# A change to a kernel

A Trainium2 kernel in Tile. Each change is traced through the code before it is run; then its result is given, and at the end why.

## The inputs

From the reference program:

~~~python
D_MODEL = 1024
BATCH = 1
SEQ = 2048
DEPTH = 1
CHUNK = 64
D_MIX = 2 * D_MODEL
SSD_WIDTH = D_MIX // 2
SSD_HEAD_DIM = 64
SSD_HEADS = SSD_WIDTH // SSD_HEAD_DIM
SSD_GROUPS = 2
SSD_STATE = 128
SSD_CONV = 4
SSD_XBC = SSD_WIDTH + 2 * SSD_GROUPS * SSD_STATE
ML_WIDTH = D_MIX - SSD_WIDTH
ML_HEADS = 8
ML_HEAD_DIM = ML_WIDTH // ML_HEADS
ML_CONV = 4
IN_COLS = (SSD_WIDTH + SSD_XBC + SSD_HEADS) + (4 * ML_WIDTH + 2 * ML_HEADS)
MOE_GROUPS = 4
EXPERTS_PER_GROUP = 8
N_EXPERTS = MOE_GROUPS * EXPERTS_PER_GROUP
TOP_K = 2
D_EXPERT = D_MODEL // 2
EPS = 1e-6
STAB_INIT = -1e30
kernel_name = "hybrid_ssd_mlstm_hiermoe_block"
_drawn_inputs = setup_inputs
def setup_inputs(seed: int = 0) -> dict:
    key = jax.random.key(seed)
    ks = jax.random.split(key, 26)
    nrm = lambda k, s, sc: jax.random.normal(k, s, jnp.float32) * sc
    dt0 = jnp.exp(jax.random.uniform(ks[6], (DEPTH, SSD_HEADS), jnp.float32, math.log(1e-3), math.log(1e-1)))
    return {
        "x": jax.random.normal(ks[0], (BATCH, SEQ, D_MODEL), jnp.float32),
        "norm1_w": 1.0 + nrm(ks[1], (DEPTH, D_MODEL), 0.02),
        "w_in": nrm(ks[2], (DEPTH, D_MODEL, IN_COLS), D_MODEL ** -0.5),
        "ssd_conv_w": nrm(ks[3], (DEPTH, SSD_CONV, SSD_XBC), SSD_CONV ** -0.5),
        "ssd_conv_b": nrm(ks[4], (DEPTH, SSD_XBC), 0.02),
        "ssd_dt_bias": dt0 + jnp.log(-jnp.expm1(-dt0)),
        "ssd_a_log": jnp.log(jax.random.uniform(ks[5], (DEPTH, SSD_HEADS), jnp.float32, 1.0, 16.0)),
        "ssd_d": 1.0 + nrm(ks[7], (DEPTH, SSD_HEADS), 0.1),
        "ssd_norm_w": 1.0 + nrm(ks[8], (DEPTH, SSD_WIDTH), 0.02),
        "ml_conv_w": nrm(ks[9], (DEPTH, ML_CONV, 2 * ML_WIDTH), ML_CONV ** -0.5),
        "ml_conv_b": nrm(ks[10], (DEPTH, 2 * ML_WIDTH), 0.02),
        "ml_i_bias": nrm(ks[11], (DEPTH, ML_HEADS), 0.1),
        "ml_f_bias": 3.0 + 3.0 * jax.random.uniform(ks[12], (DEPTH, ML_HEADS), jnp.float32),
        "ml_norm_w": 1.0 + nrm(ks[13], (DEPTH, ML_WIDTH), 0.02),
        "w_out": nrm(ks[14], (DEPTH, D_MIX, D_MODEL), D_MIX ** -0.5),
        "norm2_w": 1.0 + nrm(ks[15], (DEPTH, D_MODEL), 0.02),
        "router_g_w": nrm(ks[16], (DEPTH, D_MODEL, MOE_GROUPS), D_MODEL ** -0.5),
        "router_g_b": nrm(ks[17], (DEPTH, MOE_GROUPS), 0.01),
        "router_e_w": nrm(ks[18], (DEPTH, D_MODEL, N_EXPERTS), D_MODEL ** -0.5),
        "router_e_b": nrm(ks[19], (DEPTH, N_EXPERTS), 0.01),
        "exp_w_gate": nrm(ks[20], (DEPTH, N_EXPERTS, D_MODEL, D_EXPERT), D_MODEL ** -0.5),
        "exp_w_up": nrm(ks[21], (DEPTH, N_EXPERTS, D_MODEL, D_EXPERT), D_MODEL ** -0.5),
        "exp_w_down": nrm(ks[22], (DEPTH, N_EXPERTS, D_EXPERT, D_MODEL), D_EXPERT ** -0.5),
        "norm_f_w": 1.0 + nrm(ks[23], (D_MODEL,), 0.02),
    }
def setup_inputs(seed=0):
    import zlib
    import numpy as np
    out = dict(_drawn_inputs(seed))
    spreads = {}
    factors = {'ssd_norm_w': 10.332,
     'ml_conv_b': 4.011,
     'ml_i_bias': 64.0,
     'ml_norm_w': 16.059,
     'router_g_b': 28.155,
     'router_e_b': 19.045,
     'norm_f_w': 8.469,
     'norm2_w': 4.923}
    for name, (base, spread) in spreads.items():
        noise = np.random.default_rng([zlib.crc32(name.encode()), seed]).standard_normal(out[name].shape)
        drawn = base * np.exp(spread * noise) if base else spread * noise
        out[name] = __import__('jax').numpy.asarray(drawn.astype(out[name].dtype))
    for name, factor in factors.items():
        out[name] = (out[name] * factor).astype(out[name].dtype)
    return out
~~~

## The kernel

This version passes the check below. Parts that the changes do not touch are left out, as marked.

~~~python
from contextlib import ExitStack
import concourse.bass as bass
import concourse.tile as tile
from concourse import mybir
from concourse._compat import with_exitstack
F32 = mybir.dt.float32
F32R = mybir.dt.float32r
I32 = mybir.dt.int32
U32 = mybir.dt.uint32
AF = mybir.ActivationFunctionType
OP = mybir.AluOpType
PSUM = bass.MemoryType.PSUM
DRAM = bass.MemoryType.DRAM
D = 1024
S = 2048
T = 512
NB = S // T
L = 128
NC = T // L
KD = D // 128
SH = 16
MH = 8
NE = 32
NG = 4
FE = 512
EPS = 1e-6
NEG = -1e30
Z0, X0, B0, DT0, Q0, K0, V0, O0, I0 = 0, 1024, 2048, 2560, 2576, 3600, 4624, 5648, 6672
KSCALE = 128 ** -0.5
def bc(ap, shape):
    return ap.to_broadcast(shape)
@with_exitstack
def hybrid_block_kernel(ctx, tc, x, norm1_w, w_in, ssd_conv_w, ssd_conv_b, ssd_dt_bias, ssd_a_log,
# ... lines 34 to 37 left out
    V, A, G, PE = nc.vector, nc.scalar, nc.gpsimd, nc.tensor
    dbg = dbg or {}
    consts = ctx.enter_context(tc.tile_pool(name="consts", bufs=1))
    dram = ctx.enter_context(tc.tile_pool(name="dram", bufs=1, space=DRAM))
    x1d = dram.tile([S, D], F32, name="x1d")
    yb = dram.tile([S, D], F32, name="yb")
    mx = ExitStack()
    pers = mx.enter_context(tc.tile_pool(name="pers", bufs=1))
    hp = mx.enter_context(tc.tile_pool(name="hp", bufs=2))
    ring = mx.enter_context(tc.tile_pool(name="ring", bufs=5))
    blk = mx.enter_context(tc.tile_pool(name="blk", bufs=1))
    gcol = mx.enter_context(tc.tile_pool(name="gcol", bufs=2))
    rt = mx.enter_context(tc.tile_pool(name="rt", bufs=1))
    wp = mx.enter_context(tc.tile_pool(name="wp", bufs=2))
    tmp = mx.enter_context(tc.tile_pool(name="tmp", bufs=2))
    ps_acc = mx.enter_context(tc.tile_pool(name="ps_acc", bufs=4, space=PSUM))
    ps_y = mx.enter_context(tc.tile_pool(name="ps_y", bufs=2, space=PSUM))
    ps_s = mx.enter_context(tc.tile_pool(name="ps_s", bufs=2, space=PSUM))
    def sc(shape, name):
        return ps_s.tile(shape, F32, name=name, tag="sc")
    it = tmp.tile([128, 128], I32, name="it", tag="ta")
    G.iota(it, pattern=[[1, 128]], base=0, channel_multiplier=-1)
    ident = consts.tile([128, 128], F32, name="ident")
    V.tensor_scalar(ident, it, 0.0, None, op0=OP.is_equal)
    tri = consts.tile([128, 128], F32, name="tri")
    V.tensor_scalar(tri, it, 0.0, None, op0=OP.is_ge)
    neg = consts.tile([128, 128], F32, name="neg")
    V.tensor_scalar(neg, tri, 1.0, -NEG, op0=OP.subtract, op1=OP.mult)
    ones = consts.tile([128, 128], F32, name="ones")
    V.memset(ones, 1.0)
    selA = consts.tile([128, 24], F32R, name="selA")
    V.tensor_tensor(selA[:, 0:16], ident[:, 0:16], ident[:, 32:48], op=OP.add)
    V.tensor_tensor(selA[:, 16:24], ident[:, 64:72], ident[:, 96:104], op=OP.add)
    selB = consts.tile([64, 8], F32R, name="selB")
    V.tensor_tensor(selB, ident[0:64, 0:8], ident[0:64, 32:40], op=OP.add)
    tris = consts.tile([128, 128], F32, name="tris")
    V.tensor_scalar(tris, it, 0.0, None, op0=OP.is_gt)
    eio = consts.tile([128, NE], F32, name="eio")
    G.iota(eio, pattern=[[1, NE]], base=0, channel_multiplier=0, allow_small_or_imprecise_dtypes=True)
    gio = consts.tile([128, NE], F32, name="gio")
    G.iota(gio, pattern=[[1, NG], [0, NE // NG]], base=0, channel_multiplier=0,
           allow_small_or_imprecise_dtypes=True)
    tio = consts.tile([128, S // 128], F32, name="tio")
    G.iota(tio, pattern=[[128, S // 128]], base=0, channel_multiplier=1, allow_small_or_imprecise_dtypes=True)
    lst = dram.tile([NE * S, 8], I32, name="lst")
    pad = tmp.tile([128, 32, 8], I32, name="pad", tag="th")
    G.memset(pad, 0)
    G.memset(pad[:, :, 0:3], S)
    G.dma_start(lst.rearrange("(p a b) w -> p a (b w)", p=128, b=32),
                bc(pad.rearrange("p b w -> p (b w)")[:, None, :], [128, NE * S // 128 // 32, 256]))
    ohs = consts.tile([128, NE], F32, name="ohs")
    V.memset(ohs, 0.0)
    cnt = consts.tile([1, NE], I32, name="cnt")
    pcol = consts.tile([128, 172], F32, name="pcol")
    gb = consts.tile([128, 32], F32, name="gb")
    coef = consts.tile([128, 24], F32, name="coef")
    dco = consts.tile([128, SH], F32, name="dco")
    wgh = consts.tile([128, KD, 32], F32R, name="wgh")
    wgl = consts.tile([128, KD, 32], F32R, name="wgl")
    wr = consts.tile([128, KD, 36], F32, name="wr")
    rb = consts.tile([128, 36], F32, name="rb")
    CW_S, CW_M, CB_S, CB_M, N1, NS, NM, N2 = 0, 48, 112, 124, 140, 148, 156, 164
    if True:
        rows = tmp.tile([128, 2, 128], F32, name="rows", tag="th")
        V.memset(rows, 0.0)
        def prow(at, src, n):
            r, j = at % 124, at // 124
            nc.sync.dma_start(rows[r:r + n, j, :], src)
# ... lines 106 to 118 left out
        V.tensor_scalar(pcol[:, NM:NM + 8], pcol[:, NM:NM + 8], 0.5, None, op0=OP.mult)
        def brow(dst, src):
            nc.sync.dma_start(dst, src.to_broadcast([128, src.shape[1]]))
        brow(gb[:, 0:16], ssd_dt_bias)
# ... lines 123 to 129 left out
        wgr = tmp.tile([128, KD, 32], F32, name="wgr", tag="cacc")
# ... lines 131 to 143 left out
    def rsqrt(pool, o, v, n):
        s = pool.tile([128, n], I32, name="rs_i", tag="rs_i", bufs=2)
        V.tensor_scalar(s, v.bitcast(I32), 1, None, op0=OP.arith_shift_right)
        V.tensor_scalar(s, s, -1.0, float(0x5F3759DF), op0=OP.mult, op1=OP.add)
        r = s.bitcast(F32)
        t = pool.tile([128, n], F32, name="rs_t", tag="rs_t", bufs=2)
        for i in range(3):
            V.tensor_tensor(t, r, r, op=OP.mult)
            V.scalar_tensor_tensor(t, t, -0.5, v, op0=OP.mult, op1=OP.mult)
            V.scalar_tensor_tensor(o, t, 1.5, r, op0=OP.add, op1=OP.mult)
            r = o
    hist = pers.tile([128, 28, 3], F32, name="hist")
    G.memset(hist, 0.0)
    st = pers.tile([128, 2, T], F32, name="st")
    G.memset(st, 0.0)
    cst = pers.tile([128, MH, 129], F32, name="cst")
    G.memset(cst, 0.0)
    mlast = pers.tile([8, 1], F32, name="mlast")
    V.memset(mlast, NEG)
    zro = tmp.tile([128, T], F32, name="zro", tag="th")
    V.memset(zro, 0.0)
    br1 = pers.tile([128, T], F32R, name="br1")
    V.tensor_copy(br1, zro)
    br2 = pers.tile([64, T], F32R, name="br2")
    V.tensor_copy(br2, zro[0:64])
    def split(hi, lo, src, w=None):
        if w is None:
            A.copy(hi, src)
            V.tensor_tensor(lo, src, hi.bitcast(F32), op=OP.subtract)
        else:
            A.activation(hi, src, AF.Copy, scale=w)
            V.scalar_tensor_tensor(lo, src, w, hi.bitcast(F32), op0=OP.mult, op1=OP.subtract)
    def wpieces(w, r0, nk, c0, scale=None):
        for kp in range(nk // 2):
            raw = wp.tile([128, 2, T], F32, name="raw", tag="raw")
            a = r0 + kp * 256
            nc.sync.dma_start(raw, w[a:a + 256, c0:c0 + T].rearrange("(k p) c -> p k c", p=128))
            for k in range(2):
                hi = wp.tile([128, T], F32R, name="whi", tag="whi", bufs=3)
                lo = wp.tile([128, T], F32R, name="wlo", tag="wlo", bufs=3)
                sw = None if scale is None else pcol[:, scale + 2 * kp + k:scale + 2 * kp + k + 1]
                split(hi, lo, raw[:, k, :], sw)
                yield 2 * kp + k, hi, lo
    def accs():
        return [ps_acc.tile([128, T], F32, name="acc", tag="acc") for _ in range(4)]
    def product(kind, w, r0, nk, c0, src, scale=None):
        acc = accs()
        for k, whi, wlo in wpieces(w, r0, nk, c0, scale):
# ... lines 192 to 202 left out
    def conv(ps, ct, dest):
        n, cw, c, b = (12, CW_S, ct, CB_S + ct) if ct < 12 else (16, CW_M, ct - 12, CB_M + ct - 12)
        w = [pcol[:, cw + k * n + c:cw + k * n + c + 1] for k in range(4)]
        raw = tmp.tile([128, T + 3], F32, name="craw", tag="craw")
# ... lines 207 to 209 left out
        a = tmp.tile([128, T], F32, name="cacc", tag="cacc")
        A.activation(a, ps, AF.Identity, bias=pcol[:, b:b + 1], scale=w[3])
        for k in range(3):
            V.scalar_tensor_tensor(a, raw[:, k:k + T], w[k], a, op0=OP.mult, op1=OP.add)
        t = tmp.tile([128, T], F32, name="cth", tag="th")
        A.activation(t, a, AF.Tanh)
        V.scalar_tensor_tensor(dest, t, 1.0, a, op0=OP.add, op1=OP.mult)
    def x_load(b):
        xt = []
        for i in range(4):
            xi = wp.tile([128, D], F32, name="xi", tag="xi")
            nc.sync.dma_start(xi, x[b * T + i * 128:b * T + i * 128 + 128, :])
            xt.append(xi)
        return xt
    def h_prep(xt):
        ssq = gcol.tile([128, 4], F32, name="ssq")
        rst = gcol.tile([128, 4], F32, name="rst")
        hs = [[hp.tile([128, 4, T], F32R, name=n, tag=n) for n in ("hh", "hl")] for q in range(2)]
        for i in range(4):
            junk = tmp.tile([128, T], F32, name="junk", tag="th")
            s2 = gcol.tile([128, 2], F32, name="s2", bufs=4)
            for n in range(2):
                A.activation(junk, xt[i][:, n * T:n * T + T], AF.Square, accum_out=s2[:, n:n + 1])
            V.tensor_tensor(ssq[:, i:i + 1], s2[:, 0:1], s2[:, 1:2], op=OP.add)
            V.tensor_scalar(ssq[:, i:i + 1], ssq[:, i:i + 1], 1.0 / D, EPS, op0=OP.mult, op1=OP.add)
            rsqrt(gcol, rst[:, i:i + 1], ssq[:, i:i + 1], 1)
            A.activation(xt[i], xt[i], AF.Copy, scale=rst[:, i:i + 1])
            for q in range(2):
                tp = sc([128, 4, 128], "tp")
                for k in range(4):
                    kk = 4 * q + k
                    PE.transpose(tp[:, k, :], xt[i][:, kk * 128:kk * 128 + 128], ident)
                hh, hl = (a[:, :, i * 128:i * 128 + 128] for a in hs[q])
                split(hh, hl, tp)
        return [(hs[k // 4][0][:, k % 4, :], hs[k // 4][1][:, k % 4, :]) for k in range(KD)]
    def gates1(hs):
        gp = ps_acc.tile([32, T], F32, name="gp", tag="acc")
        n = 0
        for k in range(KD):
            for w, s in ((wgh, 0), (wgh, 1), (wgl, 0)):
                PE.matmul(gp, w[:, k, :], hs[k][s], start=n == 0, stop=n == 3 * KD - 1)
                n += 1
        gs = tmp.tile([32, T], F32, name="gs", tag="cacc")
        A.copy(gs, gp)
        gt = sc([128, NC, 32], "gt")
        for c in range(NC):
            PE.transpose(gt[:, c, :], gs[:, c * L:c * L + L], ident[0:32, 0:32])
        gg = gcol.tile([128, NC, 32], F32, name="gg")
        V.tensor_tensor(gg, gt, bc(gb[:, None, :], [128, NC, 32]), op=OP.add)
        sa = rt.tile([128, NC, 24], F32, name="sa")
        V.tensor_copy(sa[:, :, 0:16], gg[:, :, 0:16])
        V.tensor_scalar(sa[:, :, 16:24], gg[:, :, 24:32], -1.0, None, op0=OP.mult)
        sy = rt.tile([128, NC, 24], F32, name="sy")
        V.scalar_tensor_tensor(sy, sa, -1.0, sa, op0=OP.mult, op1=OP.max)
        A.activation(sy, sy, AF.Exp, scale=-1.0)
        sd = rt.tile([128, NC, 24], F32, name="sd")
        V.tensor_scalar(sd, sy, 2.0, None, op0=OP.add)
        V.reciprocal(sd, sd)
        V.tensor_tensor(sy, sy, sd, op=OP.mult)
        V.tensor_tensor(sd, sy, sy, op=OP.mult)
        sq = rt.tile([128, NC, 24], F32, name="sq")
        V.tensor_scalar(sq, sd, 1.0 / 17, None, op0=OP.mult)
        for d in (15, 13, 11, 9, 7, 5, 3):
            V.scalar_tensor_tensor(sq, sq, 1.0 / d, sd, op0=OP.add, op1=OP.mult)
        V.scalar_tensor_tensor(sq, sq, 1.0, sy, op0=OP.add, op1=OP.mult)
        V.tensor_scalar(sa, sa, 0.0, None, op0=OP.max)
        dt = gcol.tile([128, NC, 24], F32, name="dt")
        V.scalar_tensor_tensor(dt, sq, 2.0, sa, op0=OP.mult, op1=OP.add)
        ad = gcol.tile([128, NC, 24], F32, name="ad")
        V.tensor_tensor(ad, dt, bc(coef[:, None, :], [128, NC, 24]), op=OP.mult)
        return gg, dt, ad
    def gates2(gg, dt, ad):
        cp = sc([128, 2, NC * 24], "cp")
        adf = ad.rearrange("p c h -> p (c h)")
        PE.matmul(cp[:, 0, :], tri, adf, start=True, stop=True)
        PE.matmul(cp[:, 1, :], ones, adf, start=True, stop=True)
        cs = gcol.tile([128, 2, NC, 24], F32, name="cs")
        V.tensor_copy(cs.rearrange("p t c h -> p t (c h)"), cp)
        cum, tot = cs[:, 0], cs[:, 1]
        eacs = gcol.tile([128, NC, SH], F32, name="eacs")
        A.activation(eacs, cum[:, :, 0:16], AF.Exp)
        etot = gcol.tile([128, NC, SH], F32, name="etot")
        A.activation(etot, tot[:, :, 0:16], AF.Exp)
        dec = gcol.tile([128, NC, SH], F32, name="dec")
        V.tensor_tensor(dec, tot[:, :, 0:16], cum[:, :, 0:16], op=OP.subtract)
        A.activation(dec, dec, AF.Exp)
        vs = gcol.tile([128, NC, MH], F32, name="vs")
        V.tensor_tensor(vs, gg[:, :, 16:24], cum[:, :, 16:24], op=OP.subtract)
        def to_rows(src, n, name):
            r = sc([n, T], name)
            for c in range(NC):
                PE.transpose(r[:, c * L:c * L + L], src[:, c, :], ident)
            return r
        def split_rows(dst, at, n, src):
            A.copy(dst[at:at + n], src)
            V.tensor_tensor(dst[at + 32:at + 32 + n], src, dst[at:at + n].bitcast(F32), op=OP.subtract)
        split_rows(br1, 0, 16, to_rows(cum[:, :, 0:16], 16, "ra"))
        lf = tmp.tile([8, T], F32, name="lf", tag="cacc")
        A.copy(lf, to_rows(ad[:, :, 16:24], 8, "rl"))
        mr = tmp.tile([8, T + 1], F32, name="mr", tag="craw")
        V.tensor_copy(mr[:, 0:1], mlast)
        V.tensor_tensor_scan(mr[:, 1:], lf, to_rows(gg[:, :, 16:24], 8, "ri"), mlast, op0=OP.add, op1=OP.max)
        V.tensor_copy(mlast, mr[:, T:T + 1])
        ur = tmp.tile([8, T], F32, name="ur", tag="cacc")
        V.tensor_tensor(ur, to_rows(cum[:, :, 16:24], 8, "rf"), mr[:, 1:], op=OP.subtract)
        ir = tmp.tile([8, T], F32, name="ir", tag="cacc")
        V.tensor_tensor(ir.rearrange("h (c l) -> h c l", l=L), ur.rearrange("h (c l) -> h c l", l=L),
                        bc(mr[:, 0:T:L, None], [8, NC, L]), op=OP.add)
        A.activation(ir, ir, AF.Exp)
        split_rows(br1, 64, 8, ur)
        split_rows(br2, 0, 8, ir)
        mc = sc([128, NC, MH], "mc")
        for c in range(NC):
            PE.transpose(mc[:, c, :], mr[:, 1 + c * L:1 + c * L + L], ident[0:8, 0:8])
        enm = gcol.tile([128, NC, MH], F32, name="enm")
        V.tensor_scalar(enm, mc, -1.0, 88.0, op0=OP.mult, op1=OP.min)
        A.activation(enm, enm, AF.Exp)
        return dt, cum, eacs, etot, dec, vs, enm
    def route(b, x1):
        sq = rt.tile([128, 4], F32, name="rsq")
        lg = rt.tile([128, 4, 40], F32, name="lg")
        V.memset(lg[:, :, 36:40], NEG)
        r2 = rt.tile([128, 4], F32, name="r2")
        for i in range(4):
            junk = tmp.tile([128, T], F32, name="junk", tag="th")
            s2 = gcol.tile([128, 2], F32, name="s2", bufs=4)
# ... lines 336 to 340 left out
        for i in range(4):
            pl = sc([128, 36], "pl")
            for q in range(2):
# ... lines 344 to 346 left out
                xT = tmp.tile([128, 4, 128], F32, name="xT", tag="m", bufs=3)
# ... lines 348 to 352 left out
        mx8 = rt.tile([128, 4, 8], F32, name="mx8")
        ix8 = rt.tile([128, 4, 8], U32, name="ix8")
# ... lines 355 to 357 left out
        gi = rt.tile([128, 4], F32, name="gi")
        V.tensor_copy(gi, ix8[:, :, 0])
        ge = rt.tile([128, 4, 4], F32, name="ge")
        V.tensor_tensor(ge, lg[:, :, 32:36], bc(mx8[:, :, 0:1], [128, 4, 4]), op=OP.subtract)
        A.activation(ge, ge, AF.Exp)
        pg = rt.tile([128, 4], F32, name="pg")
        V.tensor_reduce(pg, ge, axis=mybir.AxisListType.X, op=OP.add)
        V.reciprocal(pg, pg)
        em = rt.tile([128, 4, NE], F32, name="em")
# ... lines 367 to 372 left out
        ei = rt.tile([128, 4, 2], F32, name="ei")
        V.tensor_copy(ei, ix8[:, :, 0:2])
        gt = rt.tile([128, 4, 2], F32, name="gates")
        ex = rt.tile([128, 4], F32, name="ex")
        V.tensor_tensor(ex, mx8[:, :, 1], mx8[:, :, 0], op=OP.subtract)
        A.activation(ex, ex, AF.Exp)
        sm = rt.tile([128, 4], F32, name="sm")
        V.tensor_scalar(sm, ex, 1.0, None, op0=OP.add)
# ... lines 381 to 383 left out
        oh = rt.tile([128, 2, 4, NE], F32, name="oh")
# ... lines 385 to 387 left out
        ob = rt.tile([128, 4, NE], F32, name="ob")
# ... lines 389 to 394 left out
        rk = rt.tile([128, 4, 2], F32, name="rk")
# ... lines 396 to 398 left out
        sl = rt.tile([128, 4, 2], I32, name="sl")
        V.scalar_tensor_tensor(sl, ei, float(S), rk, op0=OP.mult, op1=OP.add)
        tk = tio[:, 4 * b:4 * b + 4]
        fv = rt.tile([128, 4, 2], F32, name="fv")
        V.tensor_tensor(fv[:, :, 0], ei[:, :, 0], ei[:, :, 1], op=OP.is_lt)
        V.tensor_scalar(fv[:, :, 1], fv[:, :, 0], -1.0, 1.0, op0=OP.mult, op1=OP.add)
        V.scalar_tensor_tensor(fv, bc(tk[:, :, None], [128, 4, 2]), -float(S), fv, op0=OP.add, op1=OP.mult)
        en = rt.tile([128, 4, 2, 8], I32, name="ent")
        G.memset(en, 0)
        V.tensor_copy(en[:, :, :, 0], bc(tk[:, :, None], [128, 4, 2]))
        V.tensor_scalar(en[:, :, :, 1], fv, float(S), None, op0=OP.add)
        V.tensor_copy(en[:, :, 0, 2], en[:, :, 1, 1])
        V.tensor_copy(en[:, :, 1, 2], en[:, :, 0, 1])
        ef = en.bitcast(F32)
        V.tensor_copy(ef[:, :, :, 3], gt)
        V.tensor_copy(ef[:, :, :, 4], bc(r2[:, :, None], [128, 4, 2]))
# ... lines 415 to 421 left out
        if b == nblk - 1:
            pc = sc([1, NE], "pcnt")
            PE.matmul(pc, ones[:, 0:1], ohs, start=True, stop=True)
            V.tensor_scalar(cnt, pc, 127.0, None, op0=OP.add)
            V.tensor_scalar(cnt, cnt, 7, None, op0=OP.arith_shift_right)
    scat = []
    def moe():
        me = ExitStack()
        wr_ = me.enter_context(tc.tile_pool(name="m_raw", bufs=6))
        wk = me.enter_context(tc.tile_pool(name="m_w", bufs=28))
        mp = me.enter_context(tc.tile_pool(name="m_x", bufs=2))
        pa = me.enter_context(tc.tile_pool(name="m_pa", bufs=4, space=PSUM))
        pb = me.enter_context(tc.tile_pool(name="m_pb", bufs=2, space=PSUM))
        pt = me.enter_context(tc.tile_pool(name="m_pt", bufs=2, space=PSUM))
        nf = mp.tile([128, D], F32, name="nf", bufs=1)
        nc.sync.dma_start(nf, norm_f_w.to_broadcast([128, D]))
        def weights(e):
            gu, dn = [], []
            def piece(raw, col):
                hi = wk.tile([128, T], F32R, name="hi", tag="hi")
                lo = wk.tile([128, T], F32R, name="lo", tag="lo")
                if col is not None:
                    w = pcol[:, N2 + col:N2 + col + 1]
                    A.activation(hi, raw, AF.Copy, scale=w)
                    V.scalar_tensor_tensor(lo, raw, w, hi.bitcast(F32), op0=OP.mult, op1=OP.subtract)
                else:
                    A.copy(hi, raw)
                    V.tensor_tensor(lo, raw, hi.bitcast(F32), op=OP.subtract)
                return hi, lo
            for kp in range(KD // 2):
                two = []
                for w in (exp_w_gate, exp_w_up):
                    raw = wr_.tile([128, 2, T], F32, name="mraw", tag="mraw")
                    nc.sync.dma_start(raw, w[e, kp * 256:kp * 256 + 256, :].rearrange("(k p) c -> p k c", p=128))
                    two.append(raw)
                for k in range(2):
                    gu.append([piece(r[:, k, :], 2 * kp + k) for r in two])
            for f in range(4):
                raw = wr_.tile([128, 2, T], F32, name="mraw", tag="mraw")
                nc.sync.dma_start(raw, exp_w_down[e, f * 128:f * 128 + 128, :].rearrange("p (n c) -> p n c", n=2))
                dn.append([piece(raw[:, n, :], None) for n in range(2)])
            return gu, dn
        def gather(at):
            en = mp.tile([128, 8], I32, name="en", bufs=4)
            nc.sync.dma_start(en, lst[at, :])
            xg = mp.tile([128, D], F32, name="xg", bufs=3)
            G.memset(xg, 0.0)
            G.indirect_dma_start(out=xg, out_offset=None, in_=x1d,
                                 in_offset=bass.IndirectOffsetOnAxis(ap=en[:, 0:1], axis=0),
                                 bounds_check=S - 1, oob_is_err=False)
            return en, xg
        def tsplit(src, n, name):
            hi = mp.tile([128, n, 128], F32R, name=name + "h")
            lo = mp.tile([128, n, 128], F32R, name=name + "l")
            for q in range(n // 4):
                p = pt.tile([128, 4, 128], F32, name="mt", tag="mt")
                for k in range(4):
                    PE.transpose(p[:, k, :], src[:, (4 * q + k) * 128:(4 * q + k) * 128 + 128], ident)
                split(hi[:, 4 * q:4 * q + 4, :], lo[:, 4 * q:4 * q + 4, :], p)
            return hi, lo
        def up(gu, x):
            en, xg = x
            rs = en.bitcast(F32)[:, 4:5]
            xh, xl = tsplit(xg, KD, "x")
            pg = pa.tile([128, T], F32, name="pg", tag="pa")
            pu = pa.tile([128, T], F32, name="pu", tag="pa")
            for k in range(KD):
                for p, (wh, wl) in ((pg, gu[k][0]), (pu, gu[k][1])):
                    for n, (a, w) in enumerate(((xh, wh), (xl, wh), (xh, wl))):
                        PE.matmul(p, a[:, k, :], w, start=k == 0 and n == 0, stop=k == KD - 1 and n == 2)
            sg = mp.tile([128, T], F32, name="sg_")
            A.activation(sg, pg, AF.Silu, scale=rs)
            h = mp.tile([128, T], F32, name="h_", bufs=3)
            V.scalar_tensor_tensor(h, pu, rs, sg, op0=OP.mult, op1=OP.mult)
            return h
        def down(dn, x, h):
            en, xg = x
            pv = mp.tile([128, D], F32, name="pv")
            G.tensor_copy(pv, xg)
            G.indirect_dma_start(out=pv, out_offset=None, in_=yb,
                                 in_offset=bass.IndirectOffsetOnAxis(ap=en[:, 2:3], axis=0),
                                 bounds_check=S - 1, oob_is_err=False)
            hh, hl = tsplit(h, 4, "h")
            for n in range(2):
                py = pb.tile([128, T], F32, name="pyd", tag="pb")
                for f in range(4):
                    wh, wl = dn[f][n]
                    for m, (a, w) in enumerate(((hh, wh), (hl, wh), (hh, wl))):
                        PE.matmul(py, a[:, f, :], w, start=f == 0 and m == 0, stop=f == 3 and m == 2)
                s = slice(n * T, n * T + T)
                V.scalar_tensor_tensor(pv[:, s], py, en.bitcast(F32)[:, 3:4], pv[:, s], op0=OP.mult, op1=OP.add)
            G.indirect_dma_start(out=yb, out_offset=bass.IndirectOffsetOnAxis(ap=en[:, 1:2], axis=0),
                                 in_=pv, in_offset=None, bounds_check=S - 1, oob_is_err=False)
            o = mp.tile([128, D], F32, name="o_", bufs=1)
            sq = mp.tile([128, 1], F32, name="sq_")
            A.activation(o, pv, AF.Square, accum_out=sq)
            V.tensor_scalar(sq, sq, 1.0 / D, EPS, op0=OP.mult, op1=OP.add)
            r = mp.tile([128, 1], F32, name="r_")
            rsqrt(mp, r, sq, 1)
            V.scalar_tensor_tensor(o, pv, r, nf, op0=OP.mult, op1=OP.mult)
            G.indirect_dma_start(out=out, out_offset=bass.IndirectOffsetOnAxis(ap=en[:, 2:3], axis=0),
                                 in_=o, in_offset=None, bounds_check=S - 1, oob_is_err=False)
        late = None
        for e in range(NE):
            gu, dn = weights(e)
            x0 = gather(slice(e * S, e * S + 128))
            xb = gather(slice(e * S + 128, e * S + 256))
            h0 = up(gu, x0)
            if late:
                down(*late)
            late = (dn, x0, h0)
            nt = nc.values_load(cnt[0:1, e:e + 1], min_val=0, max_val=S // 128)
            with tc.If(nt > 1):
                down(dn, xb, up(gu, xb))
                with tc.If(nt > 2):
                    with tc.For_i(2, nt, 1) as t:
                        xc = gather(bass.ds(t * 128 + e * S, 128))
                        down(dn, xc, up(gu, xc))
        down(*late)
        me.close()
    hs = h_prep(x_load(0))
    gate = gates2(*gates1(hs))
    for b in range(nblk):
        t0 = b * T
        dt, cum, eacs, etot, dec, vs, enm = gate
        def hsrc(k, hs=hs):
            return hs[k]
        acc = product("c", w_in, 0, KD, B0, hsrc, N1)
        bn, ct, cbm = [], [], []
        bt = []
        for j in range(4):
            g = j % 2
            if j < 2:
                t = tmp.tile([128, T], F32, name="bt", tag="m", bufs=3)
                bt.append(t)
            else:
                t = blk.tile([128, T], F32, name="ct%d" % g)
                ct.append(t)
            conv(acc[j], 8 + j, t)
        for g in range(2):
# ... lines 562 to 564 left out
            t = blk.tile([128, NC, 128], F32, name="bn%d" % g)
# ... lines 566 to 571 left out
            t = blk.tile([128, NC, L], F32, name="cbm%d" % g)
            V.tensor_tensor(t, p, bc(tri[:, None, :], [128, NC, L]), op=OP.mult)
            cbm.append(t)
        def ssd_x(g):
            acc = product("c", w_in, 0, KD, X0 + g * T, hsrc, N1)
            xs = ring.tile([128, NC, T], F32, name="xs", tag="ring")
            for j in range(4):
                xc = tmp.tile([128, T], F32, name="xc", tag="m", bufs=3)
                conv(acc[j], 4 * g + j, xc)
                p = sc([128, NC, 128], "tx")
                for c in range(NC):
                    PE.transpose(p[:, c, :], xc[:, c * L:c * L + L], ident)
                A.copy(xs[:, :, j * 128:j * 128 + 128], p)
            return xs
        def v64(ap):
            return ap.rearrange("p (h d) -> p h d", d=64)
        def h64(ap):
            return bc(ap[:, :, None], [128, 8, 64])
        def ssd_scan(g, xs):
            hg = slice(8 * g, 8 * g + 8)
            for half in range(2):
                py = [ps_y.tile([128, T], F32, name="py", tag="py") for _ in range(2)]
                xd = []
                for ci in range(2):
                    c = 2 * half + ci
                    t = tmp.tile([128, T], F32, name="xd", tag="ta")
                    G.tensor_tensor(v64(t), v64(xs[:, c, :]), h64(dt[:, c, hg]), op=OP.mult)
                    xd.append(t)
                for q in range(4):
                    ar = sc([128, 2, 2, L], "ar")
                    sg = tmp.tile([128, 2, 2, L], F32, name="sg", tag="sg")
# ... lines 603 to 611 left out
                    m = tmp.tile([128, 2, 2, L], F32, name="m", tag="m", bufs=3)
# ... lines 613 to 619 left out
                for ci in range(2):
# ... lines 621 to 623 left out
                    y = tmp.tile([128, T], F32, name="y", tag="tb")
# ... lines 625 to 628 left out
                    xe = tmp.tile([128, T], F32, name="xe", tag="tb")
# ... lines 630 to 634 left out
        def transposed(src, nw):
            mh = blk.tile([128, 4, T], F32R, name="mh")
            ml = blk.tile([128, 4, T], F32R, name="ml")
            for j in range(4):
                p = sc([128, NC, 128], "tm")
                for c in range(NC):
                    PE.transpose(p[:, c, :], src(c, j), ident)
                w = pcol[:, nw + j:nw + j + 1]
                pf = p.rearrange("p c l -> p (c l)")
                A.activation(mh[:, j], pf, AF.Copy, scale=w)
                V.scalar_tensor_tensor(ml[:, j], pf, w, mh[:, j].bitcast(F32), op0=OP.mult, op1=OP.subtract)
            return mh, ml
        x1 = blk.tile([128, 4, D], F32, name="x1")
        nc.sync.dma_start(x1, x[t0:t0 + T, :].rearrange("(i p) d -> p i d", p=128))
        def out_quarter(u, mh, ml):
            for n in range(2):
                acc = product("t", w_out, u * T, 4, n * T, lambda k: (mh[:, k], ml[:, k]))
                for i in range(4):
                    xo = x1[:, i, n * T:n * T + T]
                    V.tensor_tensor(xo, xo, acc[i], op=OP.add)
        def ssd_gate(g, xs):
            acc = product("t", w_in, 0, KD, Z0 + g * T, hsrc, N1)
            sy2 = gcol.tile([128, 4], F32, name="sy2")
            for i in range(4):
                t = tmp.tile([128, T], F32, name="zt", tag="th")
                A.activation(t, acc[i], AF.Tanh, scale=0.5)
                z = tmp.tile([128, T], F32, name="zz", tag="cacc")
# ... lines 662 to 665 left out
            ry = gcol.tile([128, 4], F32, name="ry")
            rsqrt(gcol, ry, sy2, 4)
            for i in range(4):
                V.tensor_scalar(xs[:, i, :], xs[:, i, :], ry[:, i:i + 1], None, op0=OP.mult)
        def ssd_out(g, xs):
            mh, ml = transposed(lambda c, j: xs[:, c, j * 128:j * 128 + 128], NS + 4 * g)
            out_quarter(g, mh, ml)
        def ml_proj(u):
            q = ring.tile([128, 4, T], F32, name="q", tag="ring")
            k = ring.tile([128, 4, T], F32, name="k", tag="ring")
            v = ring.tile([128, NC, 4, 129], F32, name="v", tag="ring")
# ... lines 677 to 685 left out
        def ml_scan(u, q, k, v):
            for j in range(4):
# ... lines 688 to 690 left out
                sg = tmp.tile([128, NC, L], F32, name="msg", tag="sg")
# ... lines 692 to 698 left out
                m = tmp.tile([128, NC, L], F32, name="mm", tag="m", bufs=3)
# ... lines 700 to 703 left out
                cc = tmp.tile([128, NC], F32, name="cc", tag="cc")
# ... lines 705 to 708 left out
                kn = tmp.tile([128, NC, 128], F32, name="kn", tag="ta")
                A.copy(kn, tk)
                vw = tmp.tile([128, NC, 129], F32, name="vw", tag="tb")
                V.scalar_tensor_tensor(vw, v[:, :, j, :], KSCALE, bc(sg[:, :, L - 1:L], [128, NC, 129]),
                                       op0=OP.mult, op1=OP.mult)
                for c in range(NC):
                    s = slice(c * L, c * L + L)
                    if c % 2 == 0:
                        pn = ps_y.tile([128, 2, 129], F32, name="pn", tag="py")
# ... lines 718 to 724 left out
            dn = gcol.tile([128, NC, 4], F32, name="dn")
# ... lines 726 to 729 left out
            mv = gcol.tile([128, NC, 4, 2], F32, name="mv")
            for c in range(NC):
                for j in range(4):
                    s6 = gcol.tile([128, 6], F32, name="s6", bufs=4)
                    V.bn_stats(s6, v[:, c, j, 0:128])
                    V.bn_aggr(mv[:, c, j, :], s6)
            va = gcol.tile([128, NC, 4], F32, name="va")
# ... lines 737 to 739 left out
            rs = gcol.tile([128, NC, 4], F32, name="rs")
# ... lines 741 to 746 left out
        def ml_gate(u, v):
            acc = product("t", w_in, 0, KD, O0 + u * T, hsrc, N1)
            for i in range(4):
                t = tmp.tile([128, T], F32, name="ot", tag="th")
                A.activation(t, acc[i], AF.Tanh, scale=0.5)
                V.scalar_tensor_tensor(v[:, i, :, 0:128], t.rearrange("p (j d) -> p j d", d=128), 1.0,
                                       v[:, i, :, 0:128], op0=OP.add, op1=OP.mult)
        def ml_out(u, v):
            mh, ml = transposed(lambda c, j: v[:, c, j, 0:128], NM + 4 * u)
            out_quarter(2 + u, mh, ml)
# ... lines 757 to 768 left out
        more = b + 1 < nblk
# ... lines 770 to 780 left out
        for i in range(4):
            for o in (x1d, yb):
# ... lines 783 to 788 left out
_INS = ["x", "norm1_w", "w_in", "ssd_conv_w", "ssd_conv_b", "ssd_dt_bias", "ssd_a_log", "ssd_d", "ssd_norm_w",
# ... lines 790 to 792 left out
def kernel(**inputs):
# ... lines 794 to 798 left out
    for name in _INS:
# ... lines 800 to 803 left out
        args.append(nc.dram_tensor(f"in_{name}_dram", a.shape, mybir.dt.from_np(a.dtype), kind="ExternalInput").ap())
    args.append(nc.dram_tensor("out_0_dram", (S, D), F32, kind="ExternalOutput").ap())
# ... lines 806 to 810 left out
~~~

## The check

Each version is built for the chip and then run in the instruction-level simulator with its race detector on. The run must end, and the outputs must be finite and agree with the reference within bounds. A version can fail by a data race, a semaphore race, a deadlock, NaN or inf, wrong values, a read of memory that it has not written, or a refusal by the build. The simulator fills memory that was never written with NaN and refuses most reads of bytes that still belong to an earlier tile. Tile gives a tile its slot at its first write; tiles of one tag take their slots in the order in which the code first writes them, while other ready work may be reordered; a deadlock over slots is found when the kernel is built.

## Change 1, to the kernel above

~~~diff
--- before.py
+++ after.py
@@ -27,6 +27,7 @@
 NEG = -1e30
 Z0, X0, B0, DT0, Q0, K0, V0, O0, I0 = 0, 1024, 2048, 2560, 2576, 3600, 4624, 5648, 6672
 KSCALE = 128 ** -0.5
+RAW, WK, AHEAD, XG = 4, 26, 4, 1
 def bc(ap, shape):
     return ap.to_broadcast(shape)
 @with_exitstack
@@ -40,7 +41,6 @@
     consts = ctx.enter_context(tc.tile_pool(name="consts", bufs=1))
     dram = ctx.enter_context(tc.tile_pool(name="dram", bufs=1, space=DRAM))
     x1d = dram.tile([S, D], F32, name="x1d")
-    yb = dram.tile([S, D], F32, name="yb")
     mx = ExitStack()
     pers = mx.enter_context(tc.tile_pool(name="pers", bufs=1))
     hp = mx.enter_context(tc.tile_pool(name="hp", bufs=2))
@@ -82,12 +82,12 @@
     lst = dram.tile([NE * S, 8], I32, name="lst")
     pad = tmp.tile([128, 32, 8], I32, name="pad", tag="th")
     G.memset(pad, 0)
-    G.memset(pad[:, :, 0:3], S)
+    G.memset(pad[:, :, 0:1], S)
     G.dma_start(lst.rearrange("(p a b) w -> p a (b w)", p=128, b=32),
                 bc(pad.rearrange("p b w -> p (b w)")[:, None, :], [128, NE * S // 128 // 32, 256]))
     ohs = consts.tile([128, NE], F32, name="ohs")
     V.memset(ohs, 0.0)
-    cnt = consts.tile([1, NE], I32, name="cnt")
+    cnt = consts.tile([1, NE + 1], I32, name="cnt")
     pcol = consts.tile([128, 172], F32, name="pcol")
     gb = consts.tile([128, 32], F32, name="gb")
     coef = consts.tile([128, 24], F32, name="coef")
@@ -399,19 +399,19 @@
         sl = rt.tile([128, 4, 2], I32, name="sl")
         V.scalar_tensor_tensor(sl, ei, float(S), rk, op0=OP.mult, op1=OP.add)
         tk = tio[:, 4 * b:4 * b + 4]
-        fv = rt.tile([128, 4, 2], F32, name="fv")
-        V.tensor_tensor(fv[:, :, 0], ei[:, :, 0], ei[:, :, 1], op=OP.is_lt)
-        V.tensor_scalar(fv[:, :, 1], fv[:, :, 0], -1.0, 1.0, op0=OP.mult, op1=OP.add)
-        V.scalar_tensor_tensor(fv, bc(tk[:, :, None], [128, 4, 2]), -float(S), fv, op0=OP.add, op1=OP.mult)
+        key = rt.tile([128, 4, 2], F32, name="key")
+        V.tensor_scalar(key, rk, 256.0, float(NE), op0=OP.is_ge, op1=OP.mult)
+        V.tensor_tensor(key, key, ei, op=OP.add)
         en = rt.tile([128, 4, 2, 8], I32, name="ent")
         G.memset(en, 0)
+        ef = en.bitcast(F32)
+        V.tensor_tensor(ef[:, :, 0, 4], key[:, :, 0], key[:, :, 1], op=OP.is_gt)
+        V.tensor_tensor(ef[:, :, 1, 4], key[:, :, 0], key[:, :, 1], op=OP.is_lt)
+        V.tensor_copy(ef[:, :, 0, 5], ef[:, :, 1, 4])
+        V.tensor_copy(ef[:, :, 1, 5], ef[:, :, 0, 4])
         V.tensor_copy(en[:, :, :, 0], bc(tk[:, :, None], [128, 4, 2]))
-        V.tensor_scalar(en[:, :, :, 1], fv, float(S), None, op0=OP.add)
-        V.tensor_copy(en[:, :, 0, 2], en[:, :, 1, 1])
-        V.tensor_copy(en[:, :, 1, 2], en[:, :, 0, 1])
-        ef = en.bitcast(F32)
-        V.tensor_copy(ef[:, :, :, 3], gt)
-        V.tensor_copy(ef[:, :, :, 4], bc(r2[:, :, None], [128, 4, 2]))
+        V.tensor_copy(ef[:, :, :, 2], gt)
+        V.tensor_copy(ef[:, :, :, 3], bc(r2[:, :, None], [128, 4, 2]))
         for i in range(4):
             for n in range(2):
                 d = G.indirect_dma_start(out=lst, out_offset=bass.IndirectOffsetOnAxis(ap=sl[:, i, n:n + 1], axis=0),
@@ -422,22 +422,26 @@
         if b == nblk - 1:
             pc = sc([1, NE], "pcnt")
             PE.matmul(pc, ones[:, 0:1], ohs, start=True, stop=True)
-            V.tensor_scalar(cnt, pc, 127.0, None, op0=OP.add)
+            V.tensor_scalar(cnt[:, 0:NE], pc, 127.0, None, op0=OP.add)
+            V.tensor_reduce(cnt[:, NE:], cnt[:, 0:NE], axis=mybir.AxisListType.X, op=OP.max)
             V.tensor_scalar(cnt, cnt, 7, None, op0=OP.arith_shift_right)
     scat = []
     def moe():
         me = ExitStack()
-        wr_ = me.enter_context(tc.tile_pool(name="m_raw", bufs=6))
-        wk = me.enter_context(tc.tile_pool(name="m_w", bufs=28))
+        wr_ = me.enter_context(tc.tile_pool(name="m_raw", bufs=RAW))
+        wk = me.enter_context(tc.tile_pool(name="m_w", bufs=WK))
         mp = me.enter_context(tc.tile_pool(name="m_x", bufs=2))
         pa = me.enter_context(tc.tile_pool(name="m_pa", bufs=4, space=PSUM))
         pb = me.enter_context(tc.tile_pool(name="m_pb", bufs=2, space=PSUM))
         pt = me.enter_context(tc.tile_pool(name="m_pt", bufs=2, space=PSUM))
         nf = mp.tile([128, D], F32, name="nf", bufs=1)
         nc.sync.dma_start(nf, norm_f_w.to_broadcast([128, D]))
-        def weights(e):
-            gu, dn = [], []
-            def piece(raw, col):
+        xgs = [[mp.tile([128, D], F32, name="xg%d%d" % (i, t), bufs=1) for t in range(2)] for i in range(XG)]
+        pvs = [mp.tile([128, D], F32, name="pv%d" % t, bufs=1) for t in range(2)]
+        for t in [a for two in xgs for a in two] + pvs:
+            G.memset(t, 0.0)
+        def pieces(e):
+            def piece(raw, col, sub):
                 hi = wk.tile([128, T], F32R, name="hi", tag="hi")
                 lo = wk.tile([128, T], F32R, name="lo", tag="lo")
                 if col is not None:
@@ -446,98 +450,123 @@
                     V.scalar_tensor_tensor(lo, raw, w, hi.bitcast(F32), op0=OP.mult, op1=OP.subtract)
                 else:
                     A.copy(hi, raw)
-                    V.tensor_tensor(lo, raw, hi.bitcast(F32), op=OP.subtract)
+                    sub.tensor_tensor(lo, raw, hi.bitcast(F32), op=OP.subtract)
                 return hi, lo
+            def src(w):
+                return w[e] if isinstance(e, int) else w[bass.ds(e, 1)].rearrange("o r c -> (o r) c")
             for kp in range(KD // 2):
                 two = []
                 for w in (exp_w_gate, exp_w_up):
                     raw = wr_.tile([128, 2, T], F32, name="mraw", tag="mraw")
-                    nc.sync.dma_start(raw, w[e, kp * 256:kp * 256 + 256, :].rearrange("(k p) c -> p k c", p=128))
+                    nc.sync.dma_start(raw, src(w)[kp * 256:kp * 256 + 256, :].rearrange("(k p) c -> p k c", p=128))
                     two.append(raw)
                 for k in range(2):
-                    gu.append([piece(r[:, k, :], 2 * kp + k) for r in two])
+                    for r in two:
+                        yield piece(r[:, k, :], 2 * kp + k, V)
             for f in range(4):
                 raw = wr_.tile([128, 2, T], F32, name="mraw", tag="mraw")
-                nc.sync.dma_start(raw, exp_w_down[e, f * 128:f * 128 + 128, :].rearrange("p (n c) -> p n c", n=2))
-                dn.append([piece(raw[:, n, :], None) for n in range(2)])
-            return gu, dn
-        def gather(at):
-            en = mp.tile([128, 8], I32, name="en", bufs=4)
-            nc.sync.dma_start(en, lst[at, :])
-            xg = mp.tile([128, D], F32, name="xg", bufs=3)
-            G.memset(xg, 0.0)
-            G.indirect_dma_start(out=xg, out_offset=None, in_=x1d,
+                nc.sync.dma_start(raw, src(exp_w_down)[f * 128:f * 128 + 128, :].rearrange("p (n c) -> p n c", n=2))
+                for n in range(2):
+                    yield piece(raw[:, n, :], None, (V, G)[n])
+        def gather(dst, src, en):
+            G.indirect_dma_start(out=dst, out_offset=None, in_=src,
                                  in_offset=bass.IndirectOffsetOnAxis(ap=en[:, 0:1], axis=0),
                                  bounds_check=S - 1, oob_is_err=False)
-            return en, xg
-        def tsplit(src, n, name):
-            hi = mp.tile([128, n, 128], F32R, name=name + "h")
-            lo = mp.tile([128, n, 128], F32R, name=name + "l")
+        def tsplit(src, n, name, bufs):
+            hi = mp.tile([128, n, 128], F32R, name=name + "h", bufs=bufs)
+            lo = mp.tile([128, n, 128], F32R, name=name + "l", bufs=bufs)
             for q in range(n // 4):
                 p = pt.tile([128, 4, 128], F32, name="mt", tag="mt")
                 for k in range(4):
                     PE.transpose(p[:, k, :], src[:, (4 * q + k) * 128:(4 * q + k) * 128 + 128], ident)
                 split(hi[:, 4 * q:4 * q + 4, :], lo[:, 4 * q:4 * q + 4, :], p)
             return hi, lo
-        def up(gu, x):
-            en, xg = x
-            rs = en.bitcast(F32)[:, 4:5]
-            xh, xl = tsplit(xg, KD, "x")
-            pg = pa.tile([128, T], F32, name="pg", tag="pa")
-            pu = pa.tile([128, T], F32, name="pu", tag="pa")
+        def fetch(ats, xg):
+            r = []
+            for at, g in zip(ats, xg):
+                en = mp.tile([128, 8], I32, name="en", bufs=8)
+                nc.sync.dma_start(en, lst[at, :])
+                gather(g, x1d, en)
+                r.append((en, g))
+            return r
+        def turn(xs):
+            return [(en, *tsplit(g, KD, "x", 4)) for en, g in xs]
+        def up(w, xs):
+            ps = [[pa.tile([128, T], F32, name=n, tag="pa") for n in ("pg", "pu")] for _ in xs]
             for k in range(KD):
-                for p, (wh, wl) in ((pg, gu[k][0]), (pu, gu[k][1])):
-                    for n, (a, w) in enumerate(((xh, wh), (xl, wh), (xh, wl))):
-                        PE.matmul(p, a[:, k, :], w, start=k == 0 and n == 0, stop=k == KD - 1 and n == 2)
-            sg = mp.tile([128, T], F32, name="sg_")
-            A.activation(sg, pg, AF.Silu, scale=rs)
-            h = mp.tile([128, T], F32, name="h_", bufs=3)
-            V.scalar_tensor_tensor(h, pu, rs, sg, op0=OP.mult, op1=OP.mult)
-            return h
-        def down(dn, x, h):
-            en, xg = x
-            pv = mp.tile([128, D], F32, name="pv")
-            G.tensor_copy(pv, xg)
-            G.indirect_dma_start(out=pv, out_offset=None, in_=yb,
-                                 in_offset=bass.IndirectOffsetOnAxis(ap=en[:, 2:3], axis=0),
-                                 bounds_check=S - 1, oob_is_err=False)
-            hh, hl = tsplit(h, 4, "h")
-            for n in range(2):
-                py = pb.tile([128, T], F32, name="pyd", tag="pb")
-                for f in range(4):
-                    wh, wl = dn[f][n]
-                    for m, (a, w) in enumerate(((hh, wh), (hl, wh), (hh, wl))):
-                        PE.matmul(py, a[:, f, :], w, start=f == 0 and m == 0, stop=f == 3 and m == 2)
-                s = slice(n * T, n * T + T)
-                V.scalar_tensor_tensor(pv[:, s], py, en.bitcast(F32)[:, 3:4], pv[:, s], op0=OP.mult, op1=OP.add)
-            G.indirect_dma_start(out=yb, out_offset=bass.IndirectOffsetOnAxis(ap=en[:, 1:2], axis=0),
-                                 in_=pv, in_offset=None, bounds_check=S - 1, oob_is_err=False)
-            o = mp.tile([128, D], F32, name="o_", bufs=1)
-            sq = mp.tile([128, 1], F32, name="sq_")
-            A.activation(o, pv, AF.Square, accum_out=sq)
+                for (en, xh, xl), pp in zip(xs, ps):
+                    for p, (wh, wl) in zip(pp, (w[2 * k], w[2 * k + 1])):
+                        for n, (a, ww) in enumerate(((xh, wh), (xl, wh), (xh, wl))):
+                            PE.matmul(p, a[:, k, :], ww, start=k == 0 and n == 0, stop=k == KD - 1 and n == 2)
+            hs = []
+            for (en, xh, xl), (pg, pu) in zip(xs, ps):
+                rs = en.bitcast(F32)[:, 3:4]
+                sg = mp.tile([128, T], F32, name="sg", bufs=2)
+                A.activation(sg, pg, AF.Silu, scale=rs)
+                h = mp.tile([128, T], F32, name="h", bufs=2)
+                V.scalar_tensor_tensor(h, pu, rs, sg, op0=OP.mult, op1=OP.mult)
+                hs.append((en, h))
+            return hs
+        def down(w, hs):
+            m = len(hs)
+            sq = mp.tile([128, m], F32, name="sq%d" % m)
+            for t, (en, h) in enumerate(hs):
+                gather(pvs[t], out, en)
+            for t, (en, h) in enumerate(hs):
+                pv = pvs[t]
+                hh, hl = tsplit(h, 4, "h", 2)
+                for n in range(2):
+                    py = pb.tile([128, T], F32, name="pyd", tag="pb")
+                    for f in range(4):
+                        wh, wl = w[16 + 2 * f + n]
+                        for i, (a, ww) in enumerate(((hh, wh), (hl, wh), (hh, wl))):
+                            PE.matmul(py, a[:, f, :], ww, start=f == 0 and i == 0, stop=f == 3 and i == 2)
+                    s = slice(n * T, n * T + T)
+                    V.scalar_tensor_tensor(pv[:, s], py, en.bitcast(F32)[:, 2:3], pv[:, s], op0=OP.mult, op1=OP.add)
+                o = mp.tile([128, D], F32, name="o", bufs=2)
+                A.activation(o, pv, AF.Square, accum_out=sq[:, t:t + 1])
             V.tensor_scalar(sq, sq, 1.0 / D, EPS, op0=OP.mult, op1=OP.add)
-            r = mp.tile([128, 1], F32, name="r_")
-            rsqrt(mp, r, sq, 1)
-            V.scalar_tensor_tensor(o, pv, r, nf, op0=OP.mult, op1=OP.mult)
-            G.indirect_dma_start(out=out, out_offset=bass.IndirectOffsetOnAxis(ap=en[:, 2:3], axis=0),
-                                 in_=o, in_offset=None, bounds_check=S - 1, oob_is_err=False)
+            r = mp.tile([128, m], F32, name="r%d" % m)
+            rsqrt(mp, r, sq, m)
+            for t, (en, h) in enumerate(hs):
+                ef = en.bitcast(F32)
+                V.tensor_scalar(r[:, t:t + 1], r[:, t:t + 1], ef[:, 4:5], ef[:, 5:6], op0=OP.mult, op1=OP.add)
+                o = mp.tile([128, D], F32, name="o", bufs=2)
+                A.activation(o, nf, AF.Identity, scale=ef[:, 4:5], bias=ef[:, 5:6])
+                V.scalar_tensor_tensor(o, pvs[t], r[:, t:t + 1], o, op0=OP.mult, op1=OP.mult)
+                G.indirect_dma_start(out=out, out_offset=bass.IndirectOffsetOnAxis(ap=en[:, 0:1], axis=0),
+                                     in_=o, in_offset=None, bounds_check=S - 1, oob_is_err=False)
+        def take(it, n):
+            return [next(it) for _ in range(n)]
+        def rows(e):
+            return [slice(e * S + t * 128, e * S + t * 128 + 128) for t in range(2)]
         late = None
+        xs = turn(fetch(rows(0), xgs[0]))
+        it = pieces(0)
+        w = take(it, AHEAD)
         for e in range(NE):
-            gu, dn = weights(e)
-            x0 = gather(slice(e * S, e * S + 128))
-            xb = gather(slice(e * S + 128, e * S + 256))
-            h0 = up(gu, x0)
+            more = e + 1 < NE
+            w += list(it)
+            if more:
+                xn = fetch(rows(e + 1), xgs[(e + 1) % XG])
+            hs = up(w, xs)
+            if more:
+                xs = turn(xn)
             if late:
                 down(*late)
-            late = (dn, x0, h0)
-            nt = nc.values_load(cnt[0:1, e:e + 1], min_val=0, max_val=S // 128)
-            with tc.If(nt > 1):
-                down(dn, xb, up(gu, xb))
+            late = (w, hs)
+            if more:
+                it = pieces(e + 1)
+                w = take(it, AHEAD)
+        down(*late)
+        nmax = nc.values_load(cnt[0:1, NE:NE + 1], min_val=0, max_val=S // 128)
+        with tc.If(nmax > 2):
+            for e in range(NE):
+                nt = nc.values_load(cnt[0:1, e:e + 1], min_val=0, max_val=S // 128)
                 with tc.If(nt > 2):
+                    w = list(pieces(e))
                     with tc.For_i(2, nt, 1) as t:
-                        xc = gather(bass.ds(t * 128 + e * S, 128))
-                        down(dn, xc, up(gu, xc))
-        down(*late)
+                        down(w, up(w, turn(fetch([bass.ds(t * 128 + e * S, 128)], xgs[0][:1]))))
         me.close()
     hs = h_prep(x_load(0))
     gate = gates2(*gates1(hs))
@@ -779,7 +808,7 @@
         if more:
             gate = gates2(*g1)
         for i in range(4):
-            for o in (x1d, yb):
+            for o in (x1d, out):
                 nc.sync.dma_start(o[t0 + i * 128:t0 + i * 128 + 128, :], x1[:, i, :])
         if "x1" in dbg:
             nc.sync.dma_start(dbg["x1"][t0:t0 + T, :].rearrange("(i p) d -> p i d", p=128), x1)
~~~

### Trace

1. Hunks in order.
- Constants RAW=4, WK=26, AHEAD=4, XG=1 are added.
- DRAM tile `yb` is removed.
- `pad` sets only word 0 to S.
- `cnt` grows to [1,33].
- `route`: `fv` becomes `key`, and the entry layout becomes token, unused, gate, r2, final flag, complement.
- The last block fills `cnt[:, NE:]` with a max.
- `moe`: m_raw 6→4, m_w 28→26, persistent `xgs` and `pvs`, and a generator `pieces`. `fetch`, `turn`, `up` and `down` take tile pairs, and overflow moves behind one outer If.
- The x1 stores go to `x1d` and `out`.

2. Entry layout. Each entry is written by `G.memset(en, 0)`, then word 0 token, 2 `gt`, 3 `r2`, 4 flag, 5 complement. Readers:
- `en[:, 0:1]` for every index.
- `ef[:, 2:3]` in the down accumulation, the gate.
- `[:, 3:4]` as the up scale.
- `ef[:, 4:5]` and `ef[:, 5:6]` at the end.

All agree. `ef = en.bitcast(F32)` now precedes its first use, and no reader of `fv` or `yb` is left in the printed code.

3. Which visit of a token is final? The key is expert plus 32 when `rk` ≥ 256. The main loop covers `e*S + t*128` for t=0,1, which is ranks 0–255 in expert order. The overflow loop starts at t=2, rank 256, again in expert order.
- Token with experts 3 (rank 300) and 5 (rank 10): keys 35 and 5. Expert 5 runs in the main loop and 3 later, so entry 3 gets flag 1. Correct.
- Both below 256: the larger expert wins.
- Both above: 35 against 37, again the larger.

Keys cannot tie for distinct experts. The lines computing `rk` are left out, but `sl = ei*S + rk` shows that it is the slot offset.

4. Final arithmetic. With flag 1, `r*1+0` and `nf*1+0` give `pv*r*nf`. With flag 0, `r*0+1` and `nf*0+1` give `pv` itself. The first visit thus writes x1 plus one contribution into `out`, and the second gathers it, adds and normalises. `out` is preloaded with x1 by `for o in (x1d, out)`. The reference sum is kept.

5. Padding rows: can NaN enter? Their index is 2048, above `bounds_check=S - 1`, so gather and scatter skip them. `xg` and `pv` rows then hold zeros or finite leftovers, because `G.memset(t, 0.0)` covers all four buffers. Words 1–7 are zero, so `rs`=0, silu(0)=0, h=0, and `pv` gains 0·0. The square mean plus EPS stays positive. No row is unwritten, and the leftovers do not grow.

6. Weight indices. Four kp × two k × two sources gives w[0..15] in gate, up order, and `w[2 * k], w[2 * k + 1]` matches. Down pieces follow as f, n, so `w[16 + 2 * f + n]` ends at 23. `take(it, 4)` consumes kp=0 exactly, and `list(it)` resumes with the other 20.

7. Can 26 slots per tag starve? Number the pieces: expert 0 has 0–23, expert 1 has 24–47.
- Ahead pieces 24–27 need pieces 0 and 1 gone, read last by `up` of expert 0.
- Pieces through 39, all that `up` of expert 1 needs, require 0–13 gone, also only `up` of expert 0.
- Pieces 42–47 require six more pieces gone, of those that `up` of expert 1 or `down(*late)` reads, both traced after them.

Does that down need any of 42–47? It reads 16–23, h of expert 0, and the hh/hl, `mt`, `pyd` and `pv` tiles. None waits on expert 1's down weights, so ready work passes the blocked copies and the chain moves. A middle trip, e=15, has the same relation between e−1 and e. At e=31 there is no ahead take, and the final down needs only expert 31's own pieces.

8. `h` has bufs=2, yet at e=1 `late` holds two and `up` makes two more. The third h waits for expert 0's h to be transposed inside `down(*late)`, traced later. Those transposes need `mt` slots, whose earlier takers are in `turn(xn)`. `turn` needs xh/xl: 4 slots, two for expert 1 and two for expert 2, with expert 0's freed by its `up`. It reads xg, fed by `en` and `x1d`, and never h. The pu banks held by the waiting h are not used by down. No cycle closes. `en`: late 2, current 2, next 2, under 8.

9. Raw tiles: each kp uses two, and 4 slots hold two kp. A raw stuck behind pieces 42–47 blocks only later raws. The `en` loads on sync do not depend on it, so step 8 holds.

10. Space. Tag growth in KiB: weights 112→104, raw 24→16, xg 12→8, xh/xl 16→32, h 6→4, o 4→8. pv, sg, hh/hl and nf stay equal. The large tiles go from 198 to 196 KiB. Small additions (`en` by four slots, `sq1`, `sq2`, `r1`, `r2`, one word of `cnt`) are under 1 KiB, so the total is below the passing one. PSUM is 4+2+2 = 8 banks, with one tile per accumulation group. Four open groups in `up` therefore never clear each other's bits, since a start clears bits only in its own bank, as the Trainium skill's PSUM page says.

11. Operands.
- `sub` may be G for the lo piece: inputs raw and hi, output lo, all SBUF, so the ban on PSUM for that engine is not met.
- `A.activation(... scale=ef[:, 4:5], bias=ef[:, 5:6])` has [128,1] fp32 pointers, the form conv uses with `bias=pcol`.
- The two pointer scalars of `V.tensor_scalar(r...)` share fp32.
- The max reduce is int32 over 32 small values; max does not accumulate, and counts below 2^24 are exact in fp32. Whether the builder objects to an integer reduce output is not shown.

12. Count. The max of count+127, shifted by 7, exceeds 2 exactly when some count exceeds 256. All 33 words are written before `values_load`. The inner loads sit in the outer If and read the same finished `cnt`. In overflow one expert takes 24 of 26 slots, after the last main down has released its own.

13. Ordering on `out`. It is now written by sync stores, gathered into `pvs`, scattered, and gathered again by the next expert. The Trainium skill's DMA page says that two DMAs through one engine or queue are not ordered without a completion wait. Previously `yb`, a pool tile, carried this; `out` is an external DRAM tensor. Does the tracker see it? The accesses name `out` as a whole AP for gather and scatter, and hazards are collected per instruction from tensor accesses. If external tensors are included, expert 1's gather waits for expert 0's scatter. The printed lines neither opt out nor prove inclusion. Within one down, both gathers precede both scatters, and one expert's two tiles hold distinct tokens, so that order is harmless.

14. Reuse of `xgs[0]` and `pvs`: the next gather overwrites what transposes, or the Square and final multiply, still read. These are pool tiles with full history, so write-after-read waits arise. The junk `o` is never read, and the real `o` is freed after its scatter.

15. Weighing. Routing order, layouts, slots and space all close. The riskiest new access is `gather(pvs[t], out, en)` after the earlier scatter to `out`. What closes it is that `out` is named directly in both DMAs, so the tracker can order them. A missed dependency there would be a data race, and a refusal of the integer reduce comes next. The forecast is a pass.

Verdict before the run: it passes the check (chance of passing: 75 in 100).

### Result

The version passed the check.

## Why change 1 passed

A near version was refused by the build:

~~~text
ValueError: Not enough space for pool "m_x" with 76.625 kb per partition, max_allocated=0 in MemoryType.SB. There was 76.375 kb per partition left
  Pool allocated at kernel.py:433
  line 835, in kernel: hybrid_block_kernel(tc, *args)
~~~

From that version to this one:

~~~diff
--- before.py
+++ after.py
@@ -28,5 +28,5 @@
 Z0, X0, B0, DT0, Q0, K0, V0, O0, I0 = 0, 1024, 2048, 2560, 2576, 3600, 4624, 5648, 6672
 KSCALE = 128 ** -0.5
-RAW, WK, AHEAD, XG = 4, 27, 5, 1
+RAW, WK, AHEAD, XG = 4, 26, 4, 1
 def bc(ap, shape):
     return ap.to_broadcast(shape)
@@ -551,9 +551,10 @@
                 xn = fetch(rows(e + 1), xgs[(e + 1) % XG])
             hs = up(w, xs)
+            if more:
+                xs = turn(xn)
             if late:
                 down(*late)
             late = (w, hs)
             if more:
-                xs = turn(xn)
                 it = pieces(e + 1)
                 w = take(it, AHEAD)
~~~

The place where it could most easily have broken is SBUF space. The rule comes from the message: a pool must fit in what the pools before it leave.

`m_x` recounts from the code as follows, in KiB: `nf` 4, `xg00`/`xg01` 8, `pv0`/`pv1` 8, `xh`/`xl` 32, `hh`/`hl` 8, `sg` 4, `h` 4, `o` 8, together 76. The small tiles, padded to 32 bytes, add 20 slots: `en` 8, `sq1`/`sq2`/`r1`/`r2` 8, `rs_i`/`rs_t` 4. That is 640 bytes, giving exactly the 76.625 in the message.

The near version had `RAW, WK, AHEAD, XG = 4, 27, 5, 1`. Each step of `WK` holds one `hi` and one `lo` of 2 KiB, so 27 takes 108 KiB and left 76.375, which is 0.25 KiB short. `WK` = 26 takes 104 KiB and leaves 80.375, so 3.75 KiB stays free.

`AHEAD` and the earlier `turn(xn)` change no pool size. With 26 slots, pieces 42 to 47 wait for slots that `up` of expert 1 and `down(*late)` free, and neither reads any of those six. The build found no cycle.

Sums through `out` hold because `out` is named directly in store, gather and scatter; that this orders them is likely, and the race detector raised nothing.

On a chip. No chip run of this version is shown, and a pass in the simulator leaves that open.

The trace in hindsight. The forecast was right. Step 10 decided space: its 198 to 196 KiB recounts correctly, with small additions of about 0.3 KiB. It stopped at "below the passing one" and never formed the `m_x` total, so the 3.75 KiB margin went unseen. Step 7 decided the slots.

Step 13 rested on a guess about whether accesses to the external `out` are tracked, and step 11 left open the int32 max reduce; the pass settles the reduce for build and simulator, and for `out` shows only that no race was raised and the values agreed. Step 3 leaned on the left-out lines that compute `rk`, whose values the pass supports.

To carry over. When a change trades buffers between pools, add up each pool in bytes with its padded small tiles, and price one step of every `bufs` constant: here one step of `WK` costs 4 KiB and decided the build.
